# A change to a kernel

A Trainium2 kernel in raw Bass. Each change is traced through the code before it is run; then its result is given, and at the end why.

## The inputs

From the reference program:

~~~python
D_MODEL = 1024
BATCH = 1
SEQ = 1024
DEPTH = 2
A_HEADS = 4
A_HEAD_DIM = 64
A_WIDTH = A_HEADS * 2 * A_HEAD_DIM
Q_BLOCK = 128
B_WIDTH = 512
B_GROUPS = 4
B_GROUP_DIM = B_WIDTH // B_GROUPS
B_CHUNK = 128
C_HEADS = 8
C_HEAD_DIM = 64
C_WIDTH = C_HEADS * C_HEAD_DIM
C_PATTERNS = ((128, 1), (512, 4), (2048, 16))
C_BLOCK = 128
N_BRANCH = 3
BRANCH_WIDTH = 512
IN_COLS = 4 * A_WIDTH + 3 * B_WIDTH + 4 * C_WIDTH + N_BRANCH * D_MODEL
ROPE_THETA = 500000.0
ROPE_FRAC = 4
EPS = 1e-6
N_META = 16
D_MIX = 1024
FOURIER_HEADS = 4
FOURIER_HEAD_DIM = 64
D_FOURIER = FOURIER_HEADS * FOURIER_HEAD_DIM
POOL_WINDOWS = (2, 4, 8, 16)
N_POOL_GROUPS = 4
POOL_GROUP_DIM = 64
D_POOL = N_POOL_GROUPS * POOL_GROUP_DIM
MLA_HEADS = 4
QK_NOPE_DIM = 128
QK_ROPE_DIM = 64
V_HEAD_DIM = 128
D_ATTN = MLA_HEADS * V_HEAD_DIM
Q_LORA_RANK = 384
KV_LORA_RANK = 256
ROPE_THETA_2 = 10000.0
QUERY_BLOCK = 128
NORM_EPS = 1e-6
_drawn_inputs = setup_inputs
def setup_inputs(seed=0):
    out = dict(first_inputs(seed))
    for name, value in second_inputs(seed + 1).items():
        if name != "x":
            out[name + "_2"] = value
    return out
def setup_inputs(seed=0):
    import zlib
    import numpy as np
    out = dict(_drawn_inputs(seed))
    spreads = {}
    factors = {'lam_q1': 2.75,
     'lam_k1': 3.082,
     'lam_q2': 3.207,
     'subln_g': 4.276,
     'sgu_ln_g': 7.336,
     'sgu_ln_b': 8.0,
     'norm_w_2': 4.424,
     'pool_scale_2': 8.0,
     'q_norm_w_2': 8.0,
     'kv_norm_w_2': 8.0,
     'final_norm_w_2': 2.832}
    for name, (base, spread) in spreads.items():
        noise = np.random.default_rng([zlib.crc32(name.encode()), seed]).standard_normal(out[name].shape)
        drawn = base * np.exp(spread * noise) if base else spread * noise
        out[name] = __import__('jax').numpy.asarray(drawn.astype(out[name].dtype))
    for name, factor in factors.items():
        out[name] = (out[name] * factor).astype(out[name].dtype)
    return out
~~~

## The kernel

This version passes the check below. Parts that the changes do not touch are left out, as marked.

~~~python
import math
from contextlib import ExitStack
import numpy as np
import concourse.bass as bass
from concourse import mybir
F32 = mybir.dt.float32
F32R = mybir.dt.float32r
I32 = mybir.dt.int32
ALU = mybir.AluOpType
ACT = mybir.ActivationFunctionType
AX = mybir.AxisListType
P = 128
D = 1024
S = 1024
META = 16
L2 = S + META
DEPTH = 2
EPS = 1e-6
BIG = 1e30
GELU_A = 0.044715
GELU_C = math.sqrt(2.0 / math.pi)
MAGIC = 12582912.0
TWO_PI = 2.0 * math.pi
PC1 = 6.28125
PC2 = float(np.float32(TWO_PI - PC1))
PC3 = float(np.float32(TWO_PI - PC1 - PC2))
PI_IN = 3.1415925
SCALE1 = 0.125
SCALE2 = 192.0 ** -0.5
LAM_INIT = [0.8 - 0.6 * math.exp(-0.3 * l) for l in range(DEPTH)]
COL = {"aq": 0, "ak": 512, "av": 1024, "az": 1536, "bu": 2048, "bv": 2560, "bz": 3072,
       "cq": 3584, "ck": 4096, "cv": 4608, "cz": 5120, "gl": 5632}
HALF = L2 // 2
NF = HALF + 2
FT = [(i * P, min(P, HALF + 1 - i * P)) for i in range(5)]
TILES2 = [(i * P, min(P, L2 - i * P)) for i in range(9)]
TC1 = [(0, 512), (512, 512)]
TCN = [(0, 520), (520, 520)]
TC2 = [(0, 260), (260, 260), (520, 260), (780, 260)]
KT = [(i * 116, min(116, L2 - i * 116)) for i in range(9)]
KC = [(0, 262), (262, 260)]
LP = 640
COL2 = {"f": 0, "fg": 256, "p": 512, "pg": 768, "cq": 1024, "ckv": 1408, "kr": 1664, "ag": 1728}
# ... lines 44 to 49 stand in the diff
class Engine:
    def __init__(self, name, counts):
        self.name, self.counts = name, counts
        self.queue = []
    def wait(self, *marks):
        for m in marks:
            if isinstance(m, list):
                self.wait(*m)
            elif m is not None:
                self.queue.append((m, None, 0))
        return self
    def do(self, fn, sem=None, step=1):
        sem = sem or self.name
        self.counts[sem] = self.counts.get(sem, 0) + step
        self.queue.append((sem, fn, step))
        return (sem, self.counts[sem])
    def dma(self, sem, out, in_):
        return self.do(lambda e: e.dma_start(out, in_), sem, 16)
    def now(self):
        return (self.name, self.counts[self.name])
    def replay(self, eng, sems):
        waited = {}
        for at, fn, step in self.queue:
            if fn is None:
                if waited.get(at[0], 0) < at[1]:
                    eng.wait_ge(sems[at[0]], at[1])
                    waited[at[0]] = at[1]
            else:
                fn(eng).then_inc(sems[at], step)
class Shared:
    pass
def state(nc, t, order, stop):
    env = Shared()
    env.counts = {}
    env.pe, env.act, env.dve, env.pool, env.sp = (Engine(n, env.counts) for n in ENGINES)
    env.engine = {"dve": env.dve, "pool": env.pool}
    env.nc, env.t, env.order, env.stop = nc, t, order, stop
    env.used = []
    env.loaded = 0
    env.weights_split, env.weights_used, env.stage_split = {}, {}, {}
    env.bank = 0
    env.bank_emptied = [None, None]
    env.pt_emptied = None
    env.po_emptied = None
    env.fillers = []
    env.offset = {}
    env.gate_stored = {}
    alloc(env)
    return env
def at(env, name, off, shape, dt=F32):
    size = int(np.prod(shape[1:])) * 4
    end = off + (size + 31) // 32 * 32
    assert end <= 229344, (name, end)
    env.offset[name] = end
    return env.nc.alloc_sbuf_tensor_at(name, list(shape), dt, offset=off)
def alloc(env):
    nc = env.nc
    base = 16512
    o = base
    env.h0 = o
    env.H = (at(env, "Hhi", o, [P, 8, S], F32R), at(env, "Hlo", o + 32768, [P, 8, S], F32R))
    env.ob = at(env, "ob", o + 65536, [P, P])
    o += 66560
    env.y0 = o
    env.Y = (at(env, "Yhi", o, [P, 4, L2], F32R), at(env, "Ylo", o + 16640, [P, 4, L2], F32R))
    env.X = at(env, "X", o, [P, 8, L2])
    o += 33280
    env.stage = [at(env, f"stage{i}", o + 4096 * i, [P, 1024]) for i in range(NS)]
    o += 4096 * NS
    env.W = []
    for i in range(NR):
        env.W.append((at(env, f"Whi{i}", o, [P, 1024], F32R), at(env, f"Wlo{i}", o + 4096, [P, 1024], F32R)))
        o += 8192
    env.ident = at(env, "ident", o, [P, P])
    o += 512
    env.ones = at(env, "ones", o, [P, P])
    o += 512
    env.vec = at(env, "vec", o, [P, 128])
    o += 512
    env.st = at(env, "st", o, [P, 192])
    o += 768
    env.free0 = o
    env.pj = [nc.alloc_psum_tensor(f"pj{i}", (P, 512), F32) for i in range(2)]
    env.pS = nc.alloc_psum_tensor("pS", (P, 2048), F32)
    env.pt = nc.alloc_psum_tensor("pt", (P, 512), F32)
    env.po = nc.alloc_psum_tensor("po", (P, 512), F32)
def load(env, c):
# ... lines 137 to 140 left out
    src = env.t["wstream"][c, :, 0:n]
    got = env.sp.wait(env.stage_split.get(c - NS)).dma(f"w{s}", stage, src)
    th = env.pool.wait(got, env.weights_used.get(c - NR)).do(lambda e: e.tensor_scalar(hi, stage, 1.0, 0.0, ALU.mult, ALU.add))
    tl = env.pool.wait(th).do(lambda e: e.tensor_tensor(lo, stage, hi.bitcast(F32), ALU.subtract))
    env.stage_split[c] = tl
    env.weights_split[c] = tl
def weights(env, key, ahead=NR - 1):
# ... lines 148 to 155 left out
def passes(env, ps, w, r, ks, first=True, last=True):
# ... lines 157 to 159 left out
    def fn(e):
        for i, (a, b) in enumerate(todo):
            m = e.matmul(ps, a, b, start=first and i == 0, stop=last and i == len(todo) - 1)
        return m
    return fn
def unit(env, w, koff, K, r, t0, n, *waits):
    b = env.bank
    env.bank = 1 - b
# ... lines 168 to 170 left out
    tok = env.pe.wait(env.bank_emptied[b], *waits).do(passes(env, ps, w, r, ks))
    return b, ps, tok
def chunk(env, key, tcs, evac, koff=0, K=8, r=None, rtok=None, ahead=NR - 1):
    box = {}
    def one(i):
        if i == 0:
            box["w"] = weights(env, key, ahead)
        ci, w, wt = box["w"]
        t0, n = tcs[i]
        toks = rtok if rtok is not None else env.h_ready
        b, ps, tok = unit(env, w, koff, K, r or env.H, t0, n, wt, toks[i])
        if i == len(tcs) - 1:
            env.weights_used[ci] = tok
        env.bank_emptied[b] = evac(ps, tok, i, t0, n)
    return [lambda i=i: one(i) for i in range(len(tcs))]
# ... lines 186 to 188 left out
def fill(env, n=1):
    for _ in range(n):
        if env.fillers:
            env.fillers.pop(0)()
def split(env, src, hi, lo, *waits, eng="dve", scale=None):
    th = env.act.wait(*waits).do(lambda e: e.activation(hi, src, ACT.Copy, scale=1.0 if scale is None else scale))
    if scale is None:
        return env.engine[eng].wait(th, *waits).do(lambda e: e.tensor_tensor(lo, src, hi.bitcast(F32), ALU.subtract))
    return env.dve.wait(th, *waits).do(lambda e: e.scalar_tensor_tensor(out=lo, in0=src, scalar=scale, in1=hi.bitcast(F32),
                                                           op0=ALU.mult, op1=ALU.subtract))
def rstd_steps(env, acc, acctok, tiles, count, diag, RS, out, *waits):
    st = env.st
    full = tiles[0][1]
    nfull = sum(n == full for _, n in tiles)
    last = tiles[-1][1]
# ... lines 204 to 209 left out
    if nfull < len(tiles):
        parts.append((slice(0, last), slice(nfull, nfull + 1)))
# ... lines 212 to 214 left out
    env.po_emptied = tv
# ... lines 216 to 222 left out
    env.diag_built = td[-1]
    env.sums_done = ts
# ... lines 225 to 227 left out
    for b, tl in enumerate(banks):
        ps = env.pj[env.bank]
        bi = env.bank
        env.bank = 1 - bi
# ... lines 232 to 237 left out
        tok = env.pe.wait(td[i:i + len(tl)], env.bank_emptied[bi]).do(bc)
        t0 = tl[0][0]
        n = sum(x for _, x in tl)
        tc = env.act.wait(tok, *waits).do(lambda e, ps=ps, t0=t0, n=n: e.activation(RS[:, t0:t0 + n], ps[:, 0:n], ACT.Copy))
        env.bank_emptied[bi] = tc
# ... lines 243 to 276 left out
    env.cos = at(env, "cos", o, [P, S]); o += 4096
    env.sin = at(env, "sin", o, [P, S]); o += 4096
    env.mask = {"a": at(env, "mA", o, [P, S]), "c": at(env, "mC", o + 4096, [P, S])}; o += 8192
    env.s1 = o
    env.qk = {n: (at(env, f"{n}hi", o + 8192 * i, [P, S], F32R), at(env, f"{n}lo", o + 8192 * i + 4096, [P, S], F32R))
               for i, n in enumerate("qk")}
    o += 16384
    env.V = [at(env, f"V{i}", o + 4096 * i, [P, 8, P]) for i in range(2)]; o += 8192
    env.Z = at(env, "Z", o, [P, S]); o += 4096
    env.tmp = [at(env, f"tmp{i}", o + 2048 * i, [P, 512]) for i in range(4)]; o += 8192
    env.Pm = [[at(env, f"P{i}{m}", o + 8192 * i + 4096 * m, [P, S]) for m in range(2)] for i in range(2)]
    o += 16384
    env.PT = [at(env, f"PT{m}", o + 4096 * m, [P, 8, P]) for m in range(2)]; o += 8192
    o = env.s1
    env.U = at(env, "U", o, [P, 4, S]); o += 16384
    env.VT = at(env, "VT", o, [P, 4, S]); o += 16384
    env.bt = [at(env, f"bt{i}", o + 2048 * i, [P, 512]) for i in range(6)]; o += 12288
    env.vb = (at(env, "vbhi", o, [P, 512], F32R), at(env, "vblo", o + 2048, [P, 512], F32R)); o += 4096
    env.wc = (at(env, "wchi", o, [P, 4, P], F32R), at(env, "wclo", o + 2048, [P, 4, P], F32R)); o += 4096
    env.brow = [at(env, f"brow{i}", o + 2048 * i, [P, 512]) for i in range(3)]; o += 6144
    o = env.s1
    env.RS = at(env, "RS1", o, [P, S])
    env.diag = at(env, "diag1", o + 4096, [P, 8, P])
    env.ntmp = [at(env, f"ntmp1{i}", o + 8192 + 2048 * i, [P, 512]) for i in range(4)]
    env.TH = [at(env, f"TH{i}", o + 4096 * i, [P, S]) for i in range(4)]; o += 16384
    env.Mb = [at(env, f"Mb{i}", o + 4096 * i, [P, S]) for i in range(4)]; o += 16384
    env.mt = [at(env, f"mt{i}", o + 2048 * i, [P, 512]) for i in range(2)]; o += 4096
    env.xr = [at(env, f"xr{i}", o + 4096 * i, [P, S]) for i in range(2)]; o += 8192
    env.acc = at(env, "acc1", o, [P, S]); o += 4096
    env.sq = [at(env, f"sq1{i}", o + 2048 * i, [P, 512]) for i in range(2)]; o += 4096
    o = env.y0
    env.posi = at(env, "posi", o, [P, S], I32)
    env.ang = [at(env, f"ang{i}", o + 4096 * (i + 1), [P, S]) for i in range(5)]
    env.lam = at(env, "lam", o + 24576, [P, DEPTH, 4, 64])
    env.lamt = at(env, "lamt", o + 24576 + 2048, [P, 64])
def phase(env):
    env.ph = [e.now() for e in (env.pe, env.act, env.dve, env.pool) if e.queue]
# ... lines 314 to 316 left out
    env.diag_built = None
    env.ph = None
    c = [env.sp.dma("c0", env.ident[:, :], t["c_ident"]), env.sp.dma("c0", env.vec[:, :], t["c_vec"])]
    o1 = env.dve.do(lambda e: e.memset(env.ones[:, :], 1.0))
    env.const = [c[-1], o1]
def tables(env):
    t, st, vec = env.t, env.st, env.vec
    a, k, r, ks, posf = env.ang
    ph = env.ph
# ... lines 326 to 332 left out
    for quarter, dst in ((0.0, env.sin), (0.25, env.cos)):
# ... lines 334 to 351 left out
        y = env.act.wait(y).do(lambda e, dst=dst: e.activation(dst[:, :], r[:, :], ACT.Sin))
# ... lines 353 to 377 left out
        lt.append(env.dve.wait(env.const).do(lambda e, l=l: e.tensor_scalar(
            vec[:, 48 + l:49 + l], vec[:, 50 + l:51 + l], 0.5 * (1.0 - LAM_INIT[l]), None, ALU.mult)))
    env.nlam = [st[:, 64 + 4 * l + 3:64 + 4 * l + 4] for l in range(DEPTH)]
    env.tabtok = [tabs, lt]
def loadmasks(env):
    env.masktok = [env.sp.wait(env.ph).dma("c3", env.mask["a"][:, :], env.t["c_masks"][0, :, :]),
                    env.sp.wait(env.ph).dma("c3", env.mask["c"][:, :], env.t["c_masks"][1, :, :])][-1]
def first_x(env):
# ... lines 386 to 389 left out
    squares(env, toks, 0, TC1)
    env.x_ready = toks
def square(env, k, i, t0, n, xo, tok):
    src = env.X[:, k, xo + t0:xo + t0 + n]
    if k == 0:
        env.acctok[i] = env.act.wait(tok, env.ph).do(lambda e: e.activation(env.acc[:, t0:t0 + n], src, ACT.Square))
# ... lines 396 to 398 left out
    a = env.act.wait(tok, env.sq_added[s], env.ph).do(lambda e: e.activation(env.sq[s][:, 0:n], src, ACT.Square))
    env.acctok[i] = env.dve.wait(a, env.acctok[i]).do(lambda e: e.tensor_tensor(
        env.acc[:, t0:t0 + n], env.acc[:, t0:t0 + n], env.sq[s][:, 0:n], ALU.add))
    env.sq_added[s] = env.acctok[i]
def squares(env, toks, xo, tcs):
    env.acctok = {}
    env.sq_added = [None, None]
    env.sqn = 0
# ... lines 407 to 409 left out
def norm1(env, l):
    ph = phase(env)
# ... lines 412 to 417 left out
    env.h_ready = normalise(env, env.X, env.x_ready, env.RS, rt, TC1, lambda k: env.vec[:, 32 + 8 * l + k:33 + 8 * l + k],
# ... lines 419 to 431 left out
        env.tmp_read[0] = d
        env.tmp_read[1] = env.qktok[name][i] = split(env, t1[:, :], hi[:, t0:t0 + n], lo[:, t0:t0 + n], d, rel(), env.ph)
        return b
    return evac
def both(first, second):
    def run_both():
        first()
        second()
    return run_both
def value_units(env, key, buf, rel):
# ... lines 442 to 446 left out
    def turn(i):
# ... lines 448 to 451 left out
        env.tmp_read[i] = env.pe.wait(copied[i], env.pt_emptied, env.const).do(tr)
        env.pt_emptied = toks[i] = env.act.wait(env.tmp_read[i], rel, env.ph).do(lambda e: e.activation(
            env.V[buf][:, 4 * i:4 * i + 4, :], env.pt[:, :].rearrange("p (a b) -> p a b", a=4), ACT.Copy))
    return chunk(env, key, TC1, evac) + [lambda: turn(0), lambda: turn(1)]
def gate_units(env, l, n):
    th = env.tmp[2]
    units = []
    for d in range(8):
        if d in DIRECT[n]:
            continue
        env.gate_stored[d] = [None, None]
        def evac(ps, tok, i, t0, w, d=d):
            a = env.act.wait(tok, env.tmp_read[2], env.ph).do(lambda e: e.activation(th[:, :], ps, ACT.Tanh, scale=0.5))
            env.tmp_read[2] = env.gate_stored[d][i] = env.sp.wait(a).dma(
                "gs", env.t["gates"][l, n // 2, d, :, t0:t0 + w], th[:, :])
            return a
        units += chunk(env, ("in1", l, COL["gl"] + n * D + d * P), TC1, evac)
    return units
def evac_z(env, rel):
    th = env.tmp[2]
    def evac(ps, tok, i, t0, n):
        a = env.act.wait(tok, env.tmp_read[2], env.ph).do(lambda e: e.activation(th[:, :], ps, ACT.Tanh, scale=0.5))
        b = env.dve.wait(a, rel, env.ph).do(lambda e: e.scalar_tensor_tensor(
            out=env.Z[:, t0:t0 + n], in0=th[:, :], scalar=1.0, in1=ps, op0=ALU.add, op1=ALU.mult))
        env.tmp_read[2] = env.ztok[i] = b
        return b
    return evac
def attention(env, l, br):
    diff = br == "a"
    st, po, pt = env.st, env.po, env.pt
    env.tmp_read = [None] * 4
    env.qktok = {"q": [None] * 2, "k": [None] * 2}
    env.vtok = [[None] * 2 for _ in range(2)]
    env.ztok = [None] * 2
    env.ytok = [[], []]
    qk_used = None
    v_used = [None, None]
    z_used = [None]
# ... lines 490 to 496 left out
    pt_used = [None, None]
    mask = env.mask[br]
    key = lambda n, j: ("in1", l, COL[br + n] + j * P)
    def qk_units(j, rel):
        return (chunk(env, key("q", j), TC1, evac_qk(env, "q", -SCALE1, lambda: rel))
                + chunk(env, key("k", j), TC1, evac_qk(env, "k", 1.0, lambda: rel)))
# ... lines 503 to 506 left out
    steps = [(j, qb) for j in range(4) for qb in range(8)]
    qktok, l_cols = {}, {}
    stat = lambda s: 96 + 12 * (s % 8)
    def scores(s):
        nonlocal s_read
        j, qb = steps[s]
        nk = (qb + 1) * P
        qhi, khi = env.qk["q"], env.qk["k"]
        toks = []
        for m in range(2):
            r = slice(64 * m, 64 * m + 64)
            def fn(e, r=r, m=m, nk=nk, qb=qb):
                for c0 in range(0, nk, 512):
                    n = min(512, nk - c0)
                    out = env.pS[:, 1024 * m + c0:1024 * m + c0 + n]
                    for i, (a, b) in enumerate(((0, 0), (0, 1), (1, 0))):
                        x = e.matmul(out, qhi[a][r, qb * P:qb * P + P], khi[b][r, c0:c0 + n],
                                     start=i == 0, stop=i == 2)
                return x
            toks.append(env.pe.wait(s_read[m], env.qktok["q"][qb // 4], env.qktok["k"][0], env.qktok["k"][1] if qb >= 4 else None).do(fn))
        qktok[s] = toks
    def soft(s):
        j, qb = steps[s]
        nk = (qb + 1) * P
# ... lines 531 to 533 left out
        for m in range(2):
            p = env.Pm[s % 2][m][:, 0:nk]
            tt.append(env.dve.wait(qktok[s][m], p_used[s % 2][m], env.masktok, env.ph).do(lambda e, p=p, m=m, b=b, nk=nk, qb=qb: e.tensor_tensor_reduce(
                p, env.pS[:, 1024 * m:1024 * m + nk], mask[:, 896 - P * qb:1024],
# ... lines 538 to 544 left out
    def combine(s):
        b = stat(s)
        j, qb = steps[s]
        nk = (qb + 1) * P
# ... lines 549 to 559 left out
    def turns(s):
        j, qb = steps[s]
        nb = qb + 1
        turned[s] = []
        for m, tok in enumerate(ready[s]):
            dst = pt_of(s, m)
            for f in range(0, nb, 4):
                c = min(4, nb - f)
                if f == 0 and m == 0:
                    bank, emptied = pt, env.pt_emptied
                else:
                    b = env.bank
                    env.bank = 1 - b
                    bank, emptied = env.pj[b], env.bank_emptied[b]
                def tr(e, m=m, f=f, c=c, bank=bank):
                    for i in range(c):
                        x = e.transpose(bank[:, i * P:i * P + P], env.Pm[s % 2][m][:, (f + i) * P:(f + i) * P + P],
                                        env.ident[:, :])
                    return x
                a = env.pe.wait(tok, emptied, env.const).do(tr)
                src = bank[:, 0:c * P].rearrange("p (a b) -> p a b", a=c)
                if diff or m == 0:
                    x = env.act.wait(a, pt_used[pt_index(s, m)], env.ph).do(
                        lambda e, src=src, f=f, c=c, dst=dst: e.activation(dst[:, f:f + c, :], src, ACT.Copy))
                else:
                    x = env.dve.wait(a, pt_used[pt_index(s, m)], env.ph).do(
                        lambda e, src=src, f=f, c=c, dst=dst: e.tensor_copy(dst[:, f:f + c, :], src))
                if f == 0 and m == 0:
                    env.pt_emptied = x
                else:
                    env.bank_emptied[b] = x
                turned[s].append(x)
            p_used[s % 2][m] = a
    def values(s):
        j, qb = steps[s]
        nb = qb + 1
        v = env.V[j % 2]
        w = P if diff else 64
        def pv(e):
            for m in range(1 if diff else 2):
                for kb in range(nb):
                    x = e.matmul(po[:, m * w:m * w + w], pt_of(s, m)[:, kb, :], v[:, kb, m * w:m * w + w],
                                 start=kb == 0, stop=kb == nb - 1)
            return x
        x = env.pe.wait(turned[s], env.vtok[j % 2][0], env.vtok[j % 2][1] if nb > 4 else None, env.po_emptied).do(pv)
        for m in range(1 if diff else 2):
            pt_used[pt_index(s, m)] = x
        v_used[j % 2] = x
        return x
    ob_turned = [None]
    def normal(s, pvt):
        b = stat(s)
        ob = env.ob
        if diff:
            x = env.act.wait(pvt, ob_turned[0], env.ph).do(lambda e: e.activation(
                ob[:, :], po[:, 0:P], ACT.Square, scale=st[:, b + 4:b + 5], accum_out=st[:, b + 7:b + 8]))
            x = env.dve.wait(x).do(lambda e: e.tensor_scalar(st[:, b + 8:b + 9], st[:, b + 7:b + 8], 1.0 / P, EPS,
                                                             ALU.mult, ALU.add))
            x = env.pool.wait(x, env.const).do(lambda e: e.tensor_tensor(st[:, b + 9:b + 10], st[:, b + 8:b + 9],
                                                                         env.vec[:, 0:1], ALU.pow))
            x = env.pool.wait(x).do(lambda e: e.tensor_tensor(st[:, b + 10:b + 11], st[:, b + 9:b + 10],
                                                              st[:, b + 4:b + 5], ALU.mult))
            return env.act.wait(x).do(lambda e: e.activation(ob[:, :], po[:, 0:P], ACT.Copy, scale=st[:, b + 10:b + 11]))
        for m in range(2):
            x = env.act.wait(pvt, ready[s][m], ob_turned[0], env.ph).do(lambda e, m=m: e.activation(
                ob[:, 64 * m:64 * m + 64], po[:, 64 * m:64 * m + 64], ACT.Copy, scale=st[:, b + 4 + m:b + 5 + m]))
        return x
    def finish(s, normed):
        j, qb = steps[s]
        x = ob_turned[0] = env.pe.wait(normed).do(lambda e: e.transpose(po[:, 256:384], env.ob[:, :], env.ident[:, :]))
        yt = env.tmp[3]
        c = (qb % 4) * P
        gain = env.vec[:, 48 + l:49 + l] if diff else 0.5
        x = env.dve.wait(x, env.ztok[qb // 4], env.tmp_read[3], env.ph).do(lambda e: e.scalar_tensor_tensor(
            out=yt[:, c:c + P], in0=po[:, 256:384], scalar=gain, in1=env.Z[:, qb * P:qb * P + P],
            op0=ALU.mult, op1=ALU.mult))
        env.po_emptied = x
        if qb % 4 == 3:
            h = qb // 4
            env.tmp_read[3] = split(env, yt[:, :], env.Y[0][:, j, 512 * h:512 * h + 512],
                                    env.Y[1][:, j, 512 * h:512 * h + 512], x, env.y_free)
            env.ytok[h].append(env.tmp_read[3])
        if qb == 7:
            z_used[0] = x
    scores(0)
# ... lines 645 to 656 stand in the diff
        if s + 1 < len(steps):
            soft(s + 1)
# ... lines 659 to 667 stand in the diff
        normed = normal(s, pvt)
        if qb == 7:
            fill(env, 99)
    finish(s, normed)
    fill(env, 99)
def mixing(env, l, aside):
    t, st, bt, po, pt = env.t, env.st, env.bt, env.po, env.pt
    ph = env.ph
    rows = [env.sp.wait(ph).dma("c4", env.brow[i][:, :], t["brows"][l, i:i + 1, :].to_broadcast([P, 512])) for i in range(3)][-1]
    d = env.sp.wait(ph).dma("c5", bt[4][:, :], t["sguT"][l, :, :])
    a = env.pool.wait(d).do(lambda e: e.affine_select(
        out=bt[4][:, :].rearrange("p (g t) -> p g t", g=4), in_=bt[4][:, :].rearrange("p (g t) -> p g t", g=4),
        compare_op=ALU.is_ge, fill=0.0, base=0, pattern=[[0, 4], [1, P]], channel_multiplier=-1))
    wc_split = split(env, bt[4][:, :].rearrange("p (g t) -> p g t", g=4), env.wc[0][:, :, :], env.wc[1][:, :, :], a, ph)
    bt_used = [None] * 6
    gn = [0]
    key = lambda n, j: ("in1", l, COL["b" + n] + j * P)
    vtok = [[None] * 2 for _ in range(4)]
    utok = [[None] * 2 for _ in range(4)]
    def gelu(dst, toks, j):
        def evac(ps, tok, i, t0, n):
            g = gn[0] % 2
            gn[0] += 1
            a, b = bt[2 * g], bt[2 * g + 1]
            x = env.act.wait(tok, bt_used[2 * g], ph).do(lambda e: e.activation(a[:, :], ps, ACT.Square))
            x = env.dve.wait(x).do(lambda e: e.tensor_scalar(a[:, :], a[:, :], GELU_A, 1.0, ALU.mult, ALU.add))
            x = env.dve.wait(x, bt_used[2 * g + 1], ph).do(lambda e: e.tensor_tensor(b[:, :], a[:, :], ps, ALU.mult))
            bt_used[2 * g] = x
            x = env.act.wait(x).do(lambda e: e.activation(b[:, :], b[:, :], ACT.Tanh, scale=GELU_C))
            x = env.dve.wait(x, ph).do(lambda e: e.scalar_tensor_tensor(
                out=dst[:, j, t0:t0 + n], in0=b[:, :], scalar=1.0, in1=ps, op0=ALU.add, op1=ALU.mult))
            bt_used[2 * g + 1] = toks[j][i] = x
            return x
        return evac
    def gate(j):
        def evac(ps, tok, i, t0, n):
            g = gn[0] % 2
            gn[0] += 1
            a = bt[2 * g]
            x = env.act.wait(tok, bt_used[2 * g], ph).do(lambda e: e.activation(a[:, :], ps, ACT.Tanh, scale=0.5))
            x = rel = env.dve.wait(x).do(lambda e: e.scalar_tensor_tensor(
                out=a[:, :], in0=a[:, :], scalar=1.0, in1=ps, op0=ALU.add, op1=ALU.mult))
            x = env.pool.wait(x, utok[j][i]).do(lambda e: e.tensor_tensor(
                env.U[:, j, t0:t0 + n], env.U[:, j, t0:t0 + n], a[:, :], ALU.mult))
            bt_used[2 * g] = utok[j][i] = x
            return rel
        return evac
    v = [chunk(env, key("v", j), TC1, gelu(env.VT, vtok, j), ahead=1 if j == 1 else NR - 1) for j in range(4)]
    for u in [v[0][0], v[1][0], v[0][1], v[1][1]] + v[2] + v[3]:
        u()
        next(aside, None)
        next(aside, None)
    for j in range(4):
        env.fillers += chunk(env, key("u", j), TC1, gelu(env.U, utok, j))
        env.fillers += chunk(env, key("z", j), TC1, gate(j))
    vb_used = None
    mtok = [[], []]
    lrel = [wc_split]
    for n in range(8):
        c = slice(n * P, n * P + P)
        def tr(e, c=c):
            for g in range(4):
                x = e.transpose(pt[:, g * P:g * P + P], env.VT[:, g, c], env.ident[:, :])
            return x
        a = env.pe.wait([v[n // 4] for v in vtok], env.pt_emptied, env.const).do(tr)
        b = 96 + 16 * (n % 4)
        x = env.dve.wait(a, ph).do(lambda e, b=b: e.bn_stats(st[:, b:b + 6], pt[:, :]))
        x = env.dve.wait(x).do(lambda e, b=b: e.bn_aggr(st[:, b + 6:b + 8], st[:, b:b + 6]))
        x = env.dve.wait(x).do(lambda e, b=b: e.tensor_scalar(st[:, b + 8:b + 9], st[:, b + 7:b + 8], 4.0 * EPS, None,
                                                          ALU.add))
        x = env.pool.wait(x, env.const).do(lambda e, b=b: e.tensor_tensor(st[:, b + 9:b + 10], st[:, b + 8:b + 9],
                                                           env.vec[:, 0:1], ALU.pow))
        w = bt[4 + n % 2]
        x = env.dve.wait(x, lrel, bt_used[4 + n % 2], ph).do(lambda e, b=b, w=w: e.tensor_scalar(w[:, :], pt[:, :], st[:, b + 6:b + 7],
                                                               st[:, b + 9:b + 10], ALU.subtract, ALU.mult))
        env.pt_emptied = x
        x = env.pool.wait(x, rows).do(lambda e, w=w: e.tensor_tensor(w[:, :], w[:, :], env.brow[0][:, :], ALU.mult))
        x = env.pool.wait(x).do(lambda e, w=w: e.tensor_tensor(w[:, :], w[:, :], env.brow[1][:, :], ALU.add))
        x = split(env, w[:, :], env.vb[0][:, :], env.vb[1][:, :], x, vb_used, ph)
        bt_used[4 + n % 2] = x
        lrel = []
        for _ in range(2):
            fill(env)
# ... lines 751 to 761 left out
        env.po_emptied = x
        mtok[n // 4].append(x)
    fill(env, 99)
    for _ in aside:
        pass
    env.y_free = [env.y_free, env.tabtok]
    env.ytok = [[], []]
    for i, (t0, n) in enumerate(TC1):
# ... lines 770 to 777 left out
def merge(env, l, n, first, final):
    ph = phase(env)
    if not first:
        ph = ph + [env.tmp_read[2]]
# ... lines 782 to 788 left out
    for d in range(8):
        TH, mb = env.TH[d % 4], env.Mb[d % 4]
        for g in (d, d + 1) if d % 2 == 0 else ():
            if g in DIRECT[n]:
# ... lines 793 to 797 left out
                run(env, chunk(env, ("in1", l, COL["gl"] + n * D + g * P), TC1, evac))
        if not first:
            ld = env.sp.wait(mb_stored[d % 4], env.mtok[d], ph).dma(f"m{d % 4}", mb[:, :], env.t["merged"][d, :, :])
        if d not in DIRECT[n]:
            thtok[d] = [env.sp.wait(env.gate_stored[d], th_used[d % 4], ph).dma(
                f"gl{d % 4}", TH[:, :], env.t["gates"][l, n // 2, d, :, :])] * 2
        parts = []
        used = []
        for i, (t0, w) in enumerate(TC1):
# ... lines 807 to 811 left out
            if first:
# ... lines 813 to 815 left out
                env.bank_emptied[b] = x
            else:
# ... lines 818 to 821 left out
                env.bank_emptied[b] = x
# ... lines 823 to 838 left out
    env.y_free = env.pe.now()
    phase(env)
    env.ph = env.ph + [x for x in mb_stored if x is not None]
    if final:
        env.h_ready = h_ready
def output1(env, l):
    ph = phase(env)
    xo = META if l == DEPTH - 1 else 0
    env.acctok, env.sq_added, env.sqn = {}, [None, None], 0
    ring_added = [[], []]
    env.x_ready = []
    env.restok = []
    src = env.t["xT"] if l == 0 else env.t["xres"]
    for e_ in range(8):
        ring = env.xr[e_ % 2]
        ld = env.sp.wait(ring_added[e_ % 2], env.resready[e_], ph).dma(f"r{e_ % 2}", ring[:, :], src[e_, :, :])
# ... lines 855 to 861 left out
        run(env, chunk(env, ("out1", l, e_), TC1, evac))
# ... lines 863 to 866 left out
    env.resready = env.restok
# ... lines 868 to 871 left out
    env.resready = [None] * 8
    env.y_free = None
    for l in range(DEPTH):
        norm1(env, l)
        env.mb_stored = [None] * 4
        env.mtok = [None] * 8
        env.y_free = env.ph + list(env.restok) if l else env.ph
# ... lines 879 to 894 left out
    env.H = (at(env, "H2hi", h, [P, 8, L2], F32R), at(env, "H2lo", h + 33280, [P, 8, L2], F32R))
    env.YA = (at(env, "YAhi", h, [P, 4, L2], F32R), at(env, "YAlo", h + 16640, [P, 4, L2], F32R))
    o = h + 33280
    env.qn = (at(env, "qnhi", o, [P, L2], F32R), at(env, "qnlo", o + 4160, [P, L2], F32R)); o += 8320
    env.qr = (at(env, "qrhi", o, [P, L2], F32R), at(env, "qrlo", o + 4160, [P, L2], F32R)); o += 8320
    env.kn = (at(env, "knhi", o, [P, L2], F32R), at(env, "knlo", o + 4160, [P, L2], F32R)); o += 8320
    v0 = at(env, "V20", o, [P, 9, P]); o += 4608
    env.yt2 = at(env, "yt2", o, [P, 352]); o += 1408
    env.rt = [at(env, f"rt{i}", o + 1056 * i, [P, 260]) for i in range(2)]
# ... lines 904 to 948 left out
def square2(env, X, k, i, t0, n, tok):
    src = X[:, k, t0:t0 + n]
    if k == 0:
        env.acctok[i] = env.act.wait(tok, env.ph).do(lambda e: e.activation(env.acc2[:, t0:t0 + n], src, ACT.Square))
# ... lines 953 to 955 left out
    a = env.act.wait(tok, env.sq_added[s], env.ph).do(lambda e: e.activation(env.sq2[s][:, 0:n], src, ACT.Square))
# ... lines 957 to 999 left out
def fourier_pool(env, l):
# ... lines 1001 to 1020 left out
    f = [chunk(env, key("f", i), TC2, evac_f(i), ahead=NR - 1 - i) for i in range(2)]
# ... lines 1022 to 1051 left out
    for i in range(2):
        run(env, chunk(env, key("p", i), TC2, evac_p(i)))
# ... lines 1054 to 1066 left out
    def level(dst, src, r, s, lo, hi, *waits):
        return env.pool.wait(*waits).do(lambda e: e.tensor_tensor(dst[r, lo:hi], src[r, lo - s[0]:hi - s[0]],
                                                         src[r, lo + s[1]:hi + s[1]], ALU.add))
# ... lines 1070 to 1088 left out
    z_used = [None]
    ztok = {}
    def zsplit(i, parts, S_by_row):
        toks = []
        for r, S_ in S_by_row:
            toks.append(split(env, S_[r, 8:1048], env.z[0][r, :], env.z[1][r, :], parts, z_used, atok))
# ... lines 1095 to 1156 left out
    for i in range(2):
        run(env, chunk(env, key("fg", i), TC2, evac_fg(i)))
# ... lines 1159 to 1166 left out
    def pool_out(i, zs):
        for c, (t0, n) in enumerate(TC2):
            bi = env.bank
            env.bank = 1 - bi
            ps = env.pj[bi][:, 0:n]
# ... lines 1172 to 1175 left out
            tok = env.pe.wait(zs, pwtok, env.bank_emptied[bi]).do(pm)
            z_used[0] = tok
# ... lines 1178 to 1183 left out
            env.bank_emptied[bi] = x
# ... lines 1185 to 1188 left out
    run(env, chunk(env, key("pg", 0), TC2, evac_pg))
# ... lines 1190 to 1196 left out
    run(env, chunk(env, key("pg", 1), TC2, evac_pg))
    pool_out(1, zs1)
    phase(env)
def latent(env, l):
# ... lines 1201 to 1229 left out
    def gate_chunk(j):
# ... lines 1231 to 1239 left out
        return chunk(env, key("ag", j), TC2, evac)
# ... lines 1241 to 1250 left out
    for k in range(3):
        run(env, chunk(env, key("cq", k), TC2, evac_c(env.CQ, k, toks, sums, None)))
# ... lines 1253 to 1256 left out
    for k in range(2):
        run(env, chunk(env, key("ckv", k), TC2, evac_c(env.CK, k, toks, sums, freed)))
# ... lines 1259 to 1263 left out
    run(env, chunk(env, ("kr2", l), TC2, evac_rope(env, env.KR, 1.0, env.krtok, lambda: ph, qt[0], qt[1], rope)))
# ... lines 1265 to 1280 left out
def attention2(env, l):
# ... lines 1282 to 1294 left out
    pt_used = [None]
    def part(dst, toks, scale, rel):
        def evac(ps, tok, c, t0, n):
            toks[c] = split(env, ps, dst[0][:, t0:t0 + n], dst[1][:, t0:t0 + n], tok, rel, ph, scale=scale)
            return toks[c]
        return evac
    def rope_units(h, rel):
        return chunk(env, ("uq", l, 4 + h // 2), TC2, evac_rope(env, env.qr, -SCALE2, rtok, lambda: [rel, ph],
                                                                    env.rt[0], env.rt[1], rb),
                          K=3, r=env.QN, rtok=env.qntok)
    def q_units(h, rel):
        return chunk(env, ("uq", l, h), TC2, part(env.qn, qtok, -SCALE2, rel), K=3, r=env.QN, rtok=env.qntok)
    vt = env.P2
    def kv_units(h, rel):
        return chunk(env, ("uk", l, h), TC2, part(env.kn, ktok, None, rel), K=2, r=env.KN, rtok=env.kntok)
    def v_units(h):
        box = {}
        toks = vtok[h % 2]
        rel = v_used[h % 2]
        def one(j):
            if j == 0:
                box["w"] = weights(env, ("uv", l, h))
            ci, w, wt = box["w"]
            tiles = KT[3 * j:3 * j + 3]
            bi = env.bank
            env.bank = 1 - bi
            ps = env.pj[bi]
            def fn(e):
                for i, (t0, n) in enumerate(tiles):
                    q = 0
                    for k in range(2):
                        for a, b in ((0, 0), (1, 0), (0, 1)):
                            x = e.matmul(ps[0:n, i * P:i * P + P], env.KN[a][:, k, t0:t0 + n],
                                         w[b][:, k * P:k * P + P], start=q == 0, stop=q == 5)
                            q += 1
                return x
            tok = env.pe.wait(wt, env.kntok, env.bank_emptied[bi]).do(fn)
            if j == 2:
                env.weights_used[ci] = tok
            x = None
            full = [n for _, n in tiles]
            if full[-1] == full[0]:
                groups = [(0, 3, 116)]
            else:
                groups = [(0, 2, 116), (2, 1, full[-1])]
            xs = []
            for g0, gn, n in groups:
                xs.append(env.act.wait(tok, rel, ph).do(lambda e, g0=g0, gn=gn, n=n: e.activation(
                    env.V2[h % 2][0:n, 3 * j + g0:3 * j + g0 + gn, :],
                    ps[0:n, g0 * P:(g0 + gn) * P].rearrange("p (a b) -> p a b", a=gn), ACT.Copy)))
            for i in range(3):
                toks[3 * j + i] = xs
            env.bank_emptied[bi] = xs
        return [lambda j=j: one(j) for j in range(3)]
    run(env, rope_units(0, None))
    run(env, q_units(0, None))
    run(env, kv_units(0, None))
    run(env, v_units(0))
    steps = [(h, q) for h in range(4) for q in range(9)]
    qk, ex, turned, last = {}, {}, {}, {}
    stat = lambda s: 96 + 4 * (s % 8)
    sg = {}
    def scores(s):
        h, q = steps[s]
        q0, nq = KT[q]
        r = slice(64 * (h % 2), 64 * (h % 2) + 64)
        def fn(e):
            for c, (t0, n) in enumerate(TC2):
                out = env.pS[0:nq, 512 * c:512 * c + n]
                i = 0
                for A, B, rr in ((env.qn, env.kn, slice(0, P)), (env.qr, env.KR, r)):
                    for a, b in ((0, 0), (0, 1), (1, 0)):
                        x = e.matmul(out, A[a][rr, q0:q0 + nq], B[b][rr, t0:t0 + n], start=i == 0, stop=i == 5)
                        i += 1
            return x
        qk[s] = env.pe.wait(env.scores_read, qtok, ktok, rtok, env.krtok).do(fn)
    def soft(s):
        h, q = steps[s]
        nq = KT[q][1]
        b = stat(s)
        src = env.pS[0:nq, :].rearrange("p (c n) -> p c n", c=4)[:, :, 0:260]
        x = env.dve.wait(qk[s]).do(lambda e: e.tensor_reduce(st[0:nq, b:b + 1], src, AX.XY, ALU.min))
        x = env.act.wait(x, p_used[s % 2], ph).do(lambda e: e.activation(
            env.P2[s % 2][0:nq, :].rearrange("p (c n) -> p c n", c=4), src, ACT.Exp, bias=st[0:nq, b:b + 1],
            scale=-1.0, accum_out=st[0:nq, b + 1:b + 2]))
        env.scores_read = x
        ex[s] = x
    def inverse(s):
        nq = KT[steps[s][1]][1]
        b = stat(s)
        return env.dve.wait(ex[s]).do(lambda e: e.reciprocal(st[0:nq, b + 2:b + 3], st[0:nq, b + 1:b + 2]))
    def turns(s):
        nq = KT[steps[s][1]][1]
# ... lines 1388 to 1394 stand in the diff
                env.bank = 1 - bi
                bank, emptied = env.pj[bi], env.bank_emptied[bi]
            def tr(e, tl=tl, bank=bank):
                for i, (t0, n) in enumerate(tl):
                    x = e.transpose(bank[0:n, i * 116:i * 116 + nq], env.P2[s % 2][0:nq, t0:t0 + n],
                                    env.ident[0:nq, 0:nq])
                return x
            a = env.pe.wait(ex[s], emptied).do(tr)
            c = len(tl)
            n = tl[-1][1]
# ... lines 1405 to 1411 stand in the diff
                env.pt_emptied = x
            else:
                env.bank_emptied[bi] = x
# ... lines 1415 to 1422 stand in the diff
        nq = KT[q][1]
        def pv(e):
            for i, (t0, n) in enumerate(KT):
                x = e.matmul(po[0:nq, 0:P], env.PT2[0:n, i, 0:nq], env.V2[h % 2][0:n, i, :], start=i == 0, stop=i == 8)
            return x
        pt_used[0] = v_used[h % 2] = p = env.pe.wait(turned[s], vtok[h % 2], env.po_emptied).do(pv)
        return p
    def normal(s, p):
        nq = KT[steps[s][1]][1]
        b = stat(s)
        return env.act.wait(p, inverse(s), ob_turned, ph).do(lambda e: e.activation(
            env.ob2[0:nq, :], po[0:nq, 0:P], ACT.Copy, scale=st[0:nq, b + 2:b + 3]))
    def finish(s, normed):
        h, q = steps[s]
        q0, nq = KT[q]
        g = q // 3
        c0 = 348 * g
        w = 344 if g == 2 else 348
        ob_turned[0] = x = env.pe.wait(normed).do(lambda e: e.transpose(
            po[:, 256:256 + nq], env.ob2[0:nq, :], env.ident[0:nq, 0:nq]))
        yt = env.yt2
        x = env.dve.wait(x, sg[h, g], yt_split, ph).do(lambda e: e.tensor_tensor(
            yt[:, q0 - c0:q0 - c0 + nq], po[:, 256:256 + nq], env.SGa[:, q0 - c0:q0 - c0 + nq], ALU.mult))
        env.po_emptied = x
        if q % 3 == 2:
            sg_used[0] = x
            yt_split[0] = split(env, yt[:, 0:w], env.YA[0][:, h, c0:c0 + w], env.YA[1][:, h, c0:c0 + w], x, ph, scale=0.5)
            env.ya2.append(yt_split[0])
    def gate(h, g):
        c0 = 348 * g
        w = 344 if g == 2 else 348
        sg[h, g] = env.sp.wait(sg_used, ph).dma("sg", env.SGa[:, 0:w], env.t["agate"][h, :, c0:c0 + w])
    scores(0)
    soft(0)
    gate(0, 0)
    normed = None
    for s, (h, q) in enumerate(steps):
        if q == 0 and h < 3:
            env.fillers += v_units(h + 1)
        if s + 1 < len(steps):
            scores(s + 1)
        turns(s)
        if s + 1 < len(steps):
            soft(s + 1)
        turned_last(s)
        if normed:
            finish(s - 1, normed)
            if q % 3 == 0:
                gate(h, q // 3)
        if q == 7 and h < 3:
            rel = qk[s + 1]
            if h == 1:
                env.fillers += rope_units(2, rel)
            env.fillers += q_units(h + 1, rel) + kv_units(h + 1, rel)
            fill(env, 99)
        fill(env, 1)
        p = values(s)
        normed = normal(s, p)
    finish(s, normed)
    fill(env, 99)
def output2(env, l):
    ph = phase(env)
    env.acctok, env.sq_added, env.sqn = {}, [None, None], 0
    ring_added = [None, None]
    env.x_ready = []
    restok = []
    R = _Both(env.Y, env.YA)
    ytok = [[env.y2tok[c], env.ya2] for c in range(4)]
    for e_ in range(8):
        ring = env.xr2[e_ % 2]
        ld = env.sp.wait(ring_added[e_ % 2], env.resready[e_], ph).dma(f"r{e_ % 2}", ring[:, :], env.t["xres2"][e_, :, :])
        toks = []
        def evac(ps, tok, i, t0, n, e_=e_, ring=ring, ld=ld, toks=toks):
            x = env.dve.wait(tok, ld, ph).do(lambda e: e.tensor_tensor(env.X2[:, e_, t0:t0 + n], ps, ring[:, t0:t0 + n], ALU.add))
            square2(env, env.X2, e_, i, t0, n, x)
            toks.append(x)
            return x
        run(env, chunk(env, ("out2", l, e_), TC2, evac, r=R, rtok=ytok))
        ring_added[e_ % 2] = toks
        env.x_ready.append(toks)
# ... lines 1503 to 1506 left out
def second_block(env):
    env.scores_read = None
    X = env.X
    for l in range(DEPTH):
# ... lines 1511 to 1519 left out
        X = env.X2
# ... lines 1521 to 1675 left out
SHAPES = {"merged": (8, P, S), "gates": (DEPTH, 2, 8, P, S), "xres": (8, P, S), "xres2": (8, P, L2), "agate": (4, P, L2)}
# ... lines 1677 to 1696 left out
~~~

## The check

Each version is built for the chip and then run in the instruction-level simulator with its race detector on. The run must end, and the outputs must be finite and agree with the reference within bounds. A version can fail by a data race, a semaphore race, a deadlock, NaN or inf, wrong values, a read of memory that it has not written, or a refusal by the build. The simulator fills memory that was never written with NaN and refuses most reads of bytes that still belong to an earlier tile.

## Change 1, to the kernel above

~~~diff
--- before.py
+++ after.py
@@ -44,6 +44,7 @@
 def width(key):
     return {"uq": 384, "uk": 256, "uv": 256}.get(key[0], 1024) if key[0] != "dft" else KC[key[2]][1] * (3 if key[3] == 0 else 2)
 NR = 3
+SHARE = {"a": (1, 1, 1, 1), "c": (2, 2, 1, 3)}
 DIRECT = {0: (1, 3, 5, 7), 1: range(8), 2: ()}
 NS = 2
 ENGINES = ("pe", "act", "dve", "pool", "sp")
@@ -645,12 +646,17 @@
     soft(0)
     ready[0] = combine(0)
     gates = gate_units(env, l, 0 if diff else 2)
+    share = SHARE[br]
     normed = None
     for s, (j, qb) in enumerate(steps):
         if qb == 0:
-            z, g = chunk(env, key("z", j), TC1, evac_z(env, z_used)), gates[len(gates) // 2 * j // 4 * 2:len(gates) // 2 * (j + 1) // 4 * 2]
+            z, g = chunk(env, key("z", j), TC1, evac_z(env, z_used)), gates[2 * sum(share[0:j]):2 * sum(share[0:j + 1])]
             v = v_units(j + 1) if j < 3 else []
-            env.fillers += z + v[0:2] + [both(u, x) for u, x in zip(g, v[2:4])] + g[len(v) // 2:]
+            turn_last = v[3] if v else None
+            if v:
+                v = [v[0], both(v[1], v[2])]
+                g = [both(g[0], turn_last)] + g[1:]
+            env.fillers += z + v + g
         if s + 1 < len(steps):
             scores(s + 1)
         turns(s)
@@ -659,9 +665,11 @@
         if normed:
             finish(s - 1, normed)
         if qb == 6 and j < 3:
+            fill(env, len(env.fillers) % 2)
             env.fillers = qk_units(j + 1, qktok[s + 1]) + env.fillers
             fill(env, 4)
-        fill(env, 1)
+        if j < 3 or qb in (0, 4) or len(env.fillers) >= 8 - qb:
+            fill(env, 1)
         pvt = values(s)
         if s + 1 < len(steps):
             ready[s + 1] = combine(s + 1)
@@ -1388,7 +1396,7 @@
         turned[s] = []
         for f in range(0, 9, 4):
             tl = KT[f:f + 4]
-            if f != 4:
+            if f == 0:
                 bank, emptied = pt, env.pt_emptied
             else:
                 bi = env.bank
@@ -1405,7 +1413,7 @@
             dst = env.PT2[0:n, f:f + c, 0:nq]
             src = bank[0:n, 0:c * 116].rearrange("p (a b) -> p a b", a=c)[:, :, 0:nq]
             if f == 8:
-                last[s] = (a, dst, src)
+                last[s] = (a, dst, src, bi)
                 break
             x = env.act.wait(a, pt_used, ph).do(lambda e, dst=dst, src=src: e.activation(dst, src, ACT.Copy))
             if f == 0:
@@ -1415,8 +1423,8 @@
             turned[s].append(x)
         p_used[s % 2] = a
     def turned_last(s):
-        a, dst, src = last[s]
-        x = env.pt_emptied = env.dve.wait(a, pt_used, ph).do(lambda e: e.tensor_copy(dst, src))
+        a, dst, src, bi = last[s]
+        x = env.bank_emptied[bi] = env.dve.wait(a, pt_used, ph).do(lambda e: e.tensor_copy(dst, src))
         turned[s].append(x)
     def values(s):
         h, q = steps[s]
~~~

### Trace

1. The hunks in order:
- `SHARE = {"a": (1, 1, 1, 1), "c": (2, 2, 1, 3)}`: a host constant, with no memory of its own.
- `attention`: slices `gates` by `share`. It regroups the value units, so turn 0 rides with `v[1]` and turn 1 rides with `g[0]`. This touches `tmp`, `pt`, `pj`, `V`, semaphore `gs` and the weight ring.
- `attention`, qb 6: a parity fill before the q/k units. A condition now guards the one fill per step when j = 3.
- `attention2.turns`: the f = 8 transposes move from `pt` to a `pj` bank.
- `last[s]` also carries `bi`.
- `turned_last`: records its read in `env.bank_emptied[bi]` instead of `env.pt_emptied`.

2. Do the shares cover every gate unit once? For "a", n = 0 and `DIRECT[0]` skips 1, 3, 5, 7. Four d remain, so there are 8 units. The slices are 0:2, 2:4, 4:6, 6:8, as before. For "c", n = 2 and `DIRECT[2]` is empty, so there are 16 units. The slices are 0:4, 4:8, 8:10, 10:16. Every bound is even, so no slice cuts a two-unit chunk. Every unit is issued, since qb 7 runs `fill(env, 99)`. Both entries of each `gate_stored[d]` are therefore set before the merge.

3. Filler lists. `value_units` returns `chunk(...) + [turn(0), turn(1)]`, four entries. `v_units` itself is left out; the old slices `v[0:2]` and `v[2:4]` agree with four entries. For j < 3 the new list is z0, z1, v0, v1+turn0, g0+turn1, g1, and so on. "a" has 6 entries; "c" has 8, 8 and 6. For j = 3, `v` is empty, `turn_last` is None and unused, and the lists have 4 ("a") and 8 ("c") entries. `both(g[0], turn_last)` binds its arguments at the call, so rebinding `v` and `g` does no harm.

4. Can a weight slot be overwritten while its chunk is half issued? `load` waits on `env.weights_used.get(c - NR)`, which yields None if the old chunk's last unit has not been traced. With `ahead=NR - 1` = 2, starting chunk c may load c+2 into the slot of c-1, so c-1 must be complete. Pairs stay adjacent: z0 z1, v0 v1, g0 g1. The turns call no `weights`. At qb 6, fills for qb 0..5 have taken six entries. That leaves 0 for "a", 2 for "c" at j = 0 and 1, and 0 for "c" at j = 2. The parity fill is `fill(env, 0)` each time, and the q/k units go in at a chunk boundary. After `fill(env, 4)` both of those chunks are complete, and then the remaining gate pair runs. The question closes on `if i == len(tcs) - 1: env.weights_used[ci] = tok`, which is reached before each new chunk starts.

5. The key order changes for "c". The body of `weights`, which relates keys to `wstream`, is left out. Nothing printed fixes the old order as a constant, and `order` is an argument of `state`. No fault can be drawn from this.

6. Turns against `tmp`. `turn(i)` waits `copied[i]` and sets `tmp_read[i]`. Turn 0 now runs right after v1, when `copied[0]` and `copied[1]` exist. Turn 1 runs after g0. Between v1 and turn 1 nothing writes `tmp[0]` or `tmp[1]`; the gate evacuation uses `tmp[2]`. The q/k evacuations record reads in `tmp_read[0]` and `[1]`, but run at qb 6, while turn 1 is the fifth filler, at qb 4. The turns take `pt` through `env.pt_emptied` and update it at once, and the attention transposes wait on the same mark. The V buffer being filled is that of j+1. Its last reader, from j-1, was traced before these units were made. No overlap.

7. Schedule at j = 3. For "a", lengths before the fill are: qb 0: 4, fill; qb 1: 3 >= 7 no; qb 2: 3 >= 6 no; qb 3: 3 >= 5 no; qb 4: fill; qb 5: 2 >= 3 no; qb 6: 2 >= 2 fill; qb 7: 1 >= 1 fill. For "c", 8 entries: qb 0 fills, then 7 >= 7, 6 >= 6, down to 1 >= 1. One is taken each step.

8. Is Z ready when `finish` reads it? `finish(s-1)` runs before the fill of step s. The finish of qb 0 runs in step qb 1, after z0 was traced at qb 0. The finish of qb 4 runs in step qb 5, after z1 was traced at qb 4 for "a" and at qb 1 for "c". The finish of qb 3 reads `ztok[0]` only. So `env.ztok[qb // 4]` is never the previous head's mark. On the write side, the preceding head's last finish sets `z_used[0]` in step qb 0 before the fill, and `evac_z` holds the list itself, so the mark is seen. The z chunk stays half open for "a" over qb 1..3, but no chunk starts in between.

9. The last gate store is now later: for "a" at qb 7 instead of qb 3. Does the merge overwrite `tmp[2]` under that DMA? `tmp[2]` is at s1 + 32768, exactly `mt[0]`. `phase` covers only PE, ACT, DVE and Pool. However, `merge` has `if not first: ph = ph + [env.tmp_read[2]]`, and gates are the last filler in both branches, so `tmp_read[2]` is the last `gs` DMA. The call list is left out. Mixing appears to come first: it drains `aside` and adds `env.tabtok` to `y_free`, and the buffers from which the tables are built (`posi`, `ang`) lie in Y, which attention writes. A merge after "a" is then not the first. The waits of the left-out `mt` writes cannot be checked, but the printed merge loads use this `ph`.

10. Semaphore `gs`: the Trainium skill's DMA page warns that two DMAs in flight on one semaphore can satisfy each other's waits. Each gate ACTIVATE waits `env.tmp_read[2]`, the previous store or a z mark that follows it, and SP waits that ACTIVATE. Only one `gs` transfer is in flight at a time.

11. `attention2` banks. Take `env.bank` = 0 at entry. f = 0 uses `pt`. f = 4 uses pj0 and sets `bank` to 1. f = 8 uses pj1 and sets it back to 0. The f = 8 transposes wait `bank_emptied[1]`. That mark is replaced only in `turned_last`, so is pj1 taken in between? Between them lies only `soft(s + 1)`, which uses `pS` and `P2`. `scores(s + 1)` is earlier, and fillers and q/k/v units come after `turned_last`. When they reach pj1 they wait the DVE copy. With entry value 1 the banks swap and nothing else changes. `bi` is set in the f = 8 pass before `last[s]` stores it.

12. Shapes and removed waits. f = 8 has `KT[8:9]`, n = 112, c = 1, so it writes `bank[0:112, 0:nq]` with nq at most 116, inside a 512-column tile. VectorE may read PSUM. The source covers rows 0:112 and columns 0:nq, all just written. `pt` now has ACT as its only reader here, and `env.pt_emptied = x` from f = 0 guards the next step's write. The DVE mark left `pt` together with its read. The bank rule in the PSUM page of the Trainium skill is met, since each `pj` is one 2 KiB bank and its next writer waits the reader.

13. A cycle? The DVE queue is: reduce of s+1, then the copy of f = 8. The reduce waits `qk[s+1]`, which PE issues before the transposes of s. The copy waits the transposes and `pt_used`, an earlier PE mark. PE needs the copy only later, in `values(s)` and the fillers. The f = 8 transposes wait an earlier evacuation. No loop forms. In the first attention, turn 0 waits `copied[0]`, which follows v0 on PE, so no loop forms there either.

14. Weighing. No fault appears. The riskiest new access is the f = 8 transpose into `pj`, with its reader recorded late; `env.bank_emptied[bi]` in `turned_last`, set before any other user of that bank is traced, closes it. Next is the late gate store under the merge, closed by `env.tmp_read[2]` in `ph`. The residual doubt is the unseen weight order. The forecast is a pass.

Verdict before the run: it passes the check (chance of passing: 90 in 100).

### Result

The version passed the check.

## Why change 1 passed

A near version failed with a data race:

~~~text
RaceCondition: Single-core race (core 0)
WRITE(tmp1_79) without proper synchronization with prior op WRITE(tmp1_79) which is Activation instruction #164, but this WRITE is only synchronized with Activation instructions through #161.
Prior Instruction I-31754 : ACT Activation wait:S[s_pe]>=125 out=[dt.float32@tmp1_79_set:[[512, 128], [1, 512]]] in=[dt.float32@pj0_set:[[512, 128], [1, 512]], 0, 1, 0] func=ActivationFunctionType.Copy  update:S[s_act]++1
[cut]
~~~

From that version to this one:

~~~diff
--- before.py
+++ after.py
@@ -45,5 +45,5 @@
     return {"uq": 384, "uk": 256, "uv": 256}.get(key[0], 1024) if key[0] != "dft" else KC[key[2]][1] * (3 if key[3] == 0 else 2)
 NR = 3
-SHARE = {"a": (0, 1, 1, 2), "c": (2, 2, 2, 2)}
+SHARE = {"a": (1, 1, 1, 1), "c": (2, 2, 1, 3)}
 DIRECT = {0: (1, 3, 5, 7), 1: range(8), 2: ()}
 NS = 2
@@ -653,5 +653,9 @@
             z, g = chunk(env, key("z", j), TC1, evac_z(env, z_used)), gates[2 * sum(share[0:j]):2 * sum(share[0:j + 1])]
             v = v_units(j + 1) if j < 3 else []
-            env.fillers += z + v[0:2] + [both(u, x) for u, x in zip(g, v[2:4])] + g[len(v) // 2:]
+            turn_last = v[3] if v else None
+            if v:
+                v = [v[0], both(v[1], v[2])]
+                g = [both(g[0], turn_last)] + g[1:]
+            env.fillers += z + v + g
         if s + 1 < len(steps):
             scores(s + 1)
@@ -665,5 +669,5 @@
             env.fillers = qk_units(j + 1, qktok[s + 1]) + env.fillers
             fill(env, 4)
-        if qb in (0, 4) or len(env.fillers) >= 8 - qb or qb > 4:
+        if j < 3 or qb in (0, 4) or len(env.fillers) >= 8 - qb:
             fill(env, 1)
         pvt = values(s)
~~~

The easiest place to break is the hand-over of the two value turns. A value copy staged in `tmp[0]` or `tmp[1]` is marked as read only by its turn: `env.tmp_read[i] = env.pe.wait(copied[i], ...).do(tr)`. Every turn of a j < 3 must therefore be issued.

The near version queued the turns with `zip(g, v[2:4])`, and its `SHARE` for "a" began with 0. At j = 0 `g` was empty, so `zip` gave nothing and `g[len(v) // 2:]` gave nothing. Both turns vanished, and `tmp_read` kept its old marks. The message shows a second write of tmp1 that is ordered only through Activation #161, while the previous writer is #164, a Copy out of pj0. That is likely the value copy into `tmp[1]`, with a q evacuation at qb 6 as the later writer; the message does not name the later instruction.

Here `v = [v[0], both(v[1], v[2])]` issues turn 0 whatever `g` holds. `both(g[0], turn_last)` issues turn 1, and needs a non-empty `g`. With (1, 1, 1, 1) and (2, 2, 1, 3), each j < 3 has at least two gate units. The q/k evacuations at qb 6 come after turn 1 at qb 4, so their marks are fresh. The rule comes from the code and the message.

On a chip. No chip run of this version is shown, and a pass in the simulator leaves that open.

The trace in hindsight. Steps 3 and 6 decided it: the entry list holds v1+turn0 and g0+turn1, and turn 1 is the fifth filler, at qb 4, before the q/k evacuations. Step 3 never asked what an empty `g` would do, which is the near version's fault, and step 14 ranked the `pj` transpose as riskiest instead. In this version an empty `g` before j = 3 would fail at `g[0]` while the kernel is built, not race; it does not occur, since no share before j = 3 is 0. Step 5 left the weight order open, and step 9 guessed the block order and rested on left-out `mt` waits. The pass settles these doubts for the simulator only.

To carry over. When work units are regrouped by zipping them with a list whose length comes from a table, check the shortest entry, including zero. Confirm that each unit which releases a buffer is still issued before that buffer's next writer.
